# A change to a kernel

A Trainium2 kernel in raw Bass. Each change is traced through the code before it is run; then its result is given, and at the end why.

## The inputs

From the reference program:

~~~python
D_MODEL = 1024
BATCH = 1
SEQ = 1024
DEPTH = 1
DEC_BATCH = 8
DEC_SEQ = 1
PAST_LEN = 8192
PAGE_SIZE = 128
D_POOL = D_MODEL // 2
D_MLSTM = D_MODEL - D_POOL
POOL_WINDOWS = (2, 4, 8, 16)
POOL_GROUPS = len(POOL_WINDOWS)
POOL_GC = D_POOL // POOL_GROUPS
POOL_BUF = max(POOL_WINDOWS) - 1
NH = 4
DH = D_MLSTM // NH
MLSTM_CHUNK = 64
D_FF = 4 * D_MODEL
IN_DIM = D_POOL + 4 * D_MLSTM + 2 * NH
ALPHA = (2.0 * DEPTH) ** 0.25
BETA = (8.0 * DEPTH) ** -0.25
LN_EPS = 1e-5
kernel_name = "hymba_pool_mlstm_deepnorm_step"
_drawn_inputs = setup_inputs
def setup_inputs(seed: int = 0) -> dict:
    key = jax.random.key(seed)
    ks = jax.random.split(key, 24)
    nrm = jax.random.normal
    f32 = jnp.float32
    x_prompt = nrm(ks[0], (BATCH, SEQ, D_MODEL), f32)
    x_sample = nrm(ks[1], (DEC_BATCH, DEC_SEQ, D_MODEL), f32)
    state_pool = nrm(ks[2], (DEPTH, DEC_BATCH, POOL_BUF, D_POOL), f32)
    state_C = 0.5 * nrm(ks[3], (DEPTH, DEC_BATCH, NH, DH, DH), f32)
    state_n = 0.5 * nrm(ks[4], (DEPTH, DEC_BATCH, NH, DH), f32)
    state_m = nrm(ks[5], (DEPTH, DEC_BATCH, NH), f32)
    w_in = nrm(ks[6], (DEPTH, D_MODEL, IN_DIM), f32) * D_MODEL ** -0.5
    i_bias = 0.1 * nrm(ks[7], (DEPTH, NH), f32)
    f_bias = jnp.broadcast_to(jnp.linspace(3.0, 6.0, NH, dtype=f32), (DEPTH, NH)) + 0.1 * nrm(ks[8], (DEPTH, NH), f32)
    b_gate = jnp.concatenate([i_bias, f_bias], axis=-1)
    w_pool = nrm(ks[9], (DEPTH, POOL_GROUPS, POOL_GC, POOL_GC), f32) * POOL_GC ** -0.5
    pool_scale = 1.0 + 0.02 * nrm(ks[10], (DEPTH, D_POOL), f32)
    w_out = nrm(ks[11], (DEPTH, D_MODEL, D_MODEL), f32) * (D_MODEL ** -0.5) * BETA
    ln1_g = 1.0 + 0.02 * nrm(ks[12], (DEPTH, D_MODEL), f32)
    ln1_b = 0.02 * nrm(ks[13], (DEPTH, D_MODEL), f32)
    w_ff1 = nrm(ks[14], (DEPTH, D_MODEL, D_FF), f32) * D_MODEL ** -0.5
    b_ff1 = 0.02 * nrm(ks[15], (DEPTH, D_FF), f32)
    w_ff2 = nrm(ks[16], (DEPTH, D_FF, D_MODEL), f32) * (D_FF ** -0.5) * BETA
    b_ff2 = 0.02 * nrm(ks[17], (DEPTH, D_MODEL), f32)
    ln2_g = 1.0 + 0.02 * nrm(ks[18], (DEPTH, D_MODEL), f32)
    ln2_b = 0.02 * nrm(ks[19], (DEPTH, D_MODEL), f32)
    return {"x_prompt": x_prompt, "x_sample": x_sample,
            "state_pool": state_pool, "state_C": state_C, "state_n": state_n, "state_m": state_m,
            "w_in": w_in, "b_gate": b_gate, "w_pool": w_pool, "pool_scale": pool_scale,
            "w_out": w_out, "ln1_g": ln1_g, "ln1_b": ln1_b, "w_ff1": w_ff1, "b_ff1": b_ff1,
            "w_ff2": w_ff2, "b_ff2": b_ff2, "ln2_g": ln2_g, "ln2_b": ln2_b}
def setup_inputs(seed=0):
    import zlib
    import numpy as np
    out = dict(_drawn_inputs(seed))
    spreads = {}
    factors = {'pool_scale': 21.752,
     'ln1_g': 2.777,
     'b_ff1': 4.704,
     'b_ff2': 18.593,
     'ln2_g': 8.333,
     'ln2_b': 8.223,
     'ln1_b': 6.832}
    for name, (base, spread) in spreads.items():
        noise = np.random.default_rng([zlib.crc32(name.encode()), seed]).standard_normal(out[name].shape)
        drawn = base * np.exp(spread * noise) if base else spread * noise
        out[name] = jnp.asarray(drawn.astype(out[name].dtype))
    for name, factor in factors.items():
        out[name] = (out[name] * factor).astype(out[name].dtype)
    return out
~~~

## The kernel

This version passes the check below. Parts that the changes do not touch are left out, as marked.

~~~python
from contextlib import ExitStack
import concourse.bass as bass
from concourse import mybir
F32, F32R = mybir.dt.float32, mybir.dt.float32r
ACT = mybir.ActivationFunctionType
ALU = mybir.AluOpType
AX = mybir.AxisListType
P = 128
SEQ, NS = 1024, 8
D = 1024
KC = D // P
NT = SEQ + NS
NBLK = 3
BLK = NT // NBLK
NH, DH = 4, 128
WINDOWS = (2, 4, 8, 16)
NBUF = max(WINDOWS) - 1
NCH = SEQ // P
DFF = 4 * D
FG = 512
NG = DFF // FG
UW = 256
ALPHA = 2.0 ** 0.25
EPS = 1e-5
TILES = [(BLK * b + P * j, min(P, BLK - P * j)) for b in range(NBLK) for j in range(3)]
PROJ = [("A", 0), ("B", 0), ("A", 1), ("B", 1), ("A", 2), ("B", 2), ("A", 3), ("B", 3), ("U", 1), ("U", 0)]
U_OUT = 1 + len(PROJ)
U_FFN = U_OUT + NBLK * (D // UW)
N_GATE = NBLK
N_PROJ = N_GATE + 6 * len(PROJ)
N_OUT = N_PROJ + NBLK * KC
GATE_ROWS = 36
PAIRS = NCH // 2
def build_layer(nc, a):
    ctx = ExitStack()
    with ctx:
# ... lines 37 to 44 left out
        XROW = NT * 4
# ... lines 46 to 51 left out
        XH = at("x_hi", [P, KC, NT], o_xh, F32R)
        XL = at("x_lo", [P, KC, NT], o_xl, F32R)
        Y = at("y_acc", [P, KC, NT], o_r1)
        RAW = at("w_raw", [P, 2, KC * UW], o_raw)
        WH = at("w_hi", [P, 2, KC * UW], o_wh, F32R)
        WL = at("w_lo", [P, 2, KC * UW], o_wl, F32R)
# ... lines 58 to 60 left out
        HH = at("h_hi", [P, FG // P, NT], o_r2, F32R)
        HL = at("h_lo", [P, FG // P, NT], o_r2 + 4 * XROW, F32R)
        XNAT = at("x_nat_all", [P, len(TILES), D], o_r1)
# ... lines 64 to 67 left out
        RC = row("gate_rows", 0)
# ... lines 69 to 76 left out
        ONES = put("ones", [P, P])
        CST = put("const_T", [P, 92])
        BC = put("bc_cols", [P, 4, NH, NS])
        COLS = put("gate_cols", [P, NCH, 4, NH])
        SM = put("sample_qkv", [P, 3, NH, NS])
        ST = put("sample_tmp", [P, 10, NH, NS])
        US = put("u_last", [P, 4, NBUF + NS])
        NO = put("n_out", [P, 36])
        WSUM = put("win_state", [P, 4, NS])
        SMALL = put("small", [P, 64])
        INV = put("inv_count", [P, 16])
        TAIL = SMALL[:, 49:64]
        LNT = put("ln_stats", [P, 2, 20])
        o_lay = cur[0]
        E = put("decay", [P, 2, P])
        PT = put("probs", [P, 2, P])
        KW = put("k_weighted", [P, 2, P])
        QI = put("q_inter", [P, 2, P])
        HN = put("h_nat", [P, 2, P])
        VA = put("v_aug", [P, 2, DH + 1])
        CA = put("state_ring", [P, 3, DH + 1])
# ... lines 98 to 100 left out
        RBL = put("rows_lo", [P, NT], F32R)
        SEL = put("select", [P, 2, NH, P], F32R)
# ... lines 103 to 107 left out
        RT = at("relu", [P, 2, BLK], o_lay + 4096)
        SQ = at("relu_sq", [P, 2, BLK], o_lay + 4096 + 2 * BLK * 4)
        assert R["relu_sq"] <= o_xn
        XN = at("x_nat", [P, 2, D], o_xn)
        RS = at("res_nat", [P, 2, D], o_xn + 8192)
        GB = at("ln2_gb", [P, 2, D], o_xn)
        OUT = [at("out0", [P, D], o_xn + 8192), at("out1", [P, D], o_xn + 12288), at("out2", [P, D], o_lay)]
        UN = at("u_nat", [P, 4 * P], o_xn)
        NN = at("n_nat", [P, P], o_xn + 2048)
        bank = [ctx.enter_context(nc.psum_tensor(f"bank{i}", [P, 512], F32)) for i in range(8)]
        B_, S_, T_, D_, N_ = bank[3:8]
        def sem(name):
            return ctx.enter_context(nc.semaphore(name))
        raw_in = [sem("raw_in0"), sem("raw_in1")]
        hi_done, lo_done = sem("hi_done"), sem("lo_done")
        gemm_done, gemm_read = sem("gemm_done"), sem("gemm_read")
        x_in = [sem(f"x_in{b}") for b in range(NBLK)]
        small_in, bias_in, consts = sem("small_in"), sem("bias_in"), sem("consts")
        xT_ready, x_hi, x_lo = sem("xT_ready"), sem("x_hi_done"), sem("x_lo_done")
        stT_ready, stT_read = sem("stT_ready"), sem("stT_read")
        act_row, dve_row = sem("act_row"), sem("dve_row")
        colT, colT_read = sem("colT"), sem("colT_read")
# ... lines 130 to 134 left out
        C_ready, den_ready, r_ready, y_ready = sem("C_ready"), sem("den_ready"), sem("r_ready"), sem("y_ready")
        ncol_ready, state_out = sem("ncol_ready"), sem("state_out")
        c_in, prod_ready, smp_num = sem("c_in"), sem("prod_ready"), sem("smp_num")
        smp, smp_y, smp_n = sem("smp_step"), sem("smp_y"), sem("smp_n")
        kvs_T, kvs_read, vm_ready, outer_ready = sem("kvs_T"), sem("kvs_read"), sem("vm_ready"), sem("outer_ready")
        C_new, c_out = sem("C_new"), sem("c_out")
        win_step, pooled, mixed, mixed_read = sem("win_step"), sem("pooled"), sem("mixed"), sem("mixed_read")
        nat_T, nat_read, nat_out, outs = sem("nat_T"), sem("nat_read"), sem("nat_out"), sem("outs")
        cat_hi, cat_lo = sem("cat_hi"), sem("cat_lo")
        xn_in = [sem("xn_in0"), sem("xn_in1")]
        mixT_ready, res_done, ln_dve, ln_sqrt, ln_norm = (
            sem("mixT_ready"), sem("res_done"), sem("ln_dve"), sem("ln_sqrt"), sem("ln_norm"))
        nT_ready, xv_ready, x1_hi, x1_lo, x1_acc = (
# ... lines 148 to 154 stand in the diff
        block = ctx.enter_context(nc.Block())
        def wslot(t, s):
            return t[:, s % 2, :].rearrange("p (k n) -> p k n", k=KC)
        def wslot2(t, s):
            return t[:, s % 2, :].rearrange("p (k n) -> p k n", k=FG // P)
        def gslot(t):
            return t[:, 0, 0:KC * GATE_ROWS].rearrange("p (k n) -> p k n", k=KC)
        def blk(b):
            return slice(BLK * b, BLK * (b + 1))
# ... lines 164 to 167 left out
        G1, B1, B2, PS, BF = 0, 8, 16, 24, 28
        n0T = CST[:, 60:92].rearrange("p (b h) -> p h b", h=NH)
        pr, sa = slice(0, SEQ), slice(SEQ, NT)
        raw_count = [0, 0]
        RAW_AT = []
        for u in range(U_FFN):
            raw_count[u % 2] += 32 if 1 <= u <= 8 else 16
# ... lines 175 to 180 stand in the diff
            t0, n = TILES[t]
            np_ = min(n, SEQ - t0)
            parts = [(tile[0:np_, :], dram_p[0, t0:t0 + np_, :])]
            if np_ < n:
                parts.append((tile[np_:n, :], dram_s[:, 0, :]))
# ... lines 186 to 190 left out
        def arrived(t, n_slots):
            return 16 * (t // n_slots + 1 + (t == len(TILES) - 1))
        def pair(p):
            h, j = p // PAIRS, p % PAIRS
            return h, j, slice(2 * P * j, 2 * P * (j + 1))
        def gap_pair(u, i):
            gap = 6 * (u - 3) + i
            return (gap % 3, gap // 3) if gap >= 0 else (None, None)
# ... lines 199 to 204 stand in the diff
                token_dma(sp, XNAT[0:TILES[t][1], t, :], a["x_prompt"], a["x_sample"], t, True, x_in[0])
            with nc.allow_non_contiguous_dma(reason="eight gate columns"):
                sp.dma_start(wslot(RAW, 0)[:, :, 0:2 * NH], w_in_v[:, :, 2560:2568]).then_inc(raw_in[0], 16)
            for t in range(3, len(TILES)):
                token_dma(sp, XNAT[0:TILES[t][1], t, :], a["x_prompt"], a["x_sample"], t, True, x_in[t // 3])
            for u in range(1, U_OUT):
                kind, j = PROJ[u - 1]
                if u >= 2:
                    sp.wait_ge(lo_done, u - 1)
                slot = wslot(RAW, u)
                if kind == "U":
                    sp.dma_start(slot, w_in_v[:, :, UW * j:UW * (j + 1)]).then_inc(raw_in[u % 2], 16)
# ... lines 217 to 250 left out
        def _(pool):
# ... lines 252 to 311 left out
            for t in range(len(TILES)):
                for x in ((0, 1) if t == 0 else (t + 1,)):
                    if x < len(TILES):
                        if x >= 2:
                            pool.wait_ge(res_done, x - 1)
                        token_dma(pool, XN[0:TILES[x][1], x % 2, :], a["x_prompt"], a["x_sample"], x, True, xn_in[x % 2])
# ... lines 318 to 320 left out
                if t % 3 == 2:
                    x1_hi_part(pool, t)
            pool.wait_ge(res_done, len(TILES))
            for i, name in enumerate(("ln2_g", "ln2_b")):
# ... lines 325 to 331 stand in the diff
            pool.wait_ge(state_out, 16 * NH)
        @block.scalar
        def _(act):
            A = nc.scalar.activation
            r = 0
            for name, n in (("ln1_g", 8), ("ln1_b", 8), ("b_ff2", 8), ("pool_scale", 4), ("b_ff1", 32)):
# ... lines 338 to 342 left out
            with nc.allow_non_contiguous_dma(reason="a few words"):
                act.dma_start(SMALL[0:NH, 0:1], a["b_gate"][0:1, 0:NH].rearrange("a h -> h a")).then_inc(bias_in, 16)
                act.dma_start(SMALL[0:NH, 1:2], a["b_gate"][0:1, NH:2 * NH].rearrange("a h -> h a")).then_inc(bias_in, 16)
                act.dma_start(SMALL[0:NH, 8:16], a["state_m"][0].rearrange("b h -> h b")).then_inc(bias_in, 16)
            def split_hi(u):
                act.wait_ge(raw_in[u % 2], RAW_AT[u])
                if u >= 2:
                    act.wait_ge(gemm_done, outputs_to(u - 2))
                if u == 0:
                    act.wait_ge(dve_row, ROW_PAD)
                    A(gslot(WH)[:, :, 0:NH], wslot(RAW, 0)[:, :, 0:NH], ACT.Copy)
                    A(gslot(WH)[:, :, 32:32 + NH], wslot(RAW, 0)[:, :, NH:2 * NH], ACT.Copy).then_inc(hi_done, 1)
                else:
                    A(WH[:, u % 2, :], RAW[:, u % 2, :], ACT.Copy).then_inc(hi_done, 1)
# ... lines 357 to 407 left out
            def decay_and_v(p):
# ... lines 409 to 412 left out
                for i in range(2):
                    A(E[:, i, :], B_[:, P * i:P * (i + 1)], ACT.Exp,
                      bias=COLS[:, 2 * j + i, 0, h:h + 1]).then_inc(E_ready, 1)
# ... lines 416 to 426 left out
            for u in range(1, U_OUT):
                split_hi(u + 1)
# ... lines 429 to 431 left out
                for i in range(6):
                    evac(u, i)
                    part, p = gap_pair(u, i)
                    if part == 0:
# ... lines 436 to 456 stand in the diff
                act.wait_ge(ln_dve, 4 * t + 2)
                A(LNT[0:n, q, 15:16], LNT[0:n, q, 14:15], ACT.Sqrt).then_inc(ln_sqrt, 1)
            def x1_T(t):
                n = TILES[t][1]
                act.wait_ge(nT_ready, t + 1)
                if t:
                    act.wait_ge(x1_acc, t)
                else:
                    act.wait_ge(vm_ready, 8)
                    act.wait_ge(outer_ready, 8)
                for f in range(KC):
                    A(XV[:, f, 0:n], (T_, D_)[f // 4][:, P * (f % 4):P * (f % 4) + n], ACT.Identity,
# ... lines 469 to 476 stand in the diff
                    A(UN[0:NBUF + NS, :], B_[0:NBUF + NS, :], ACT.Copy).then_inc(nat_read, 1)
                    act.wait_ge(kvs_T, 1)
# ... lines 479 to 526 stand in the diff
                A(LNT[0:n, q, 15:16], LNT[0:n, q, 14:15], ACT.Sqrt).then_inc(l2_sqrt, 1)
                act.wait_ge(l2_dve, 4 * t + 4)
                if t >= 3:
                    act.wait_ge(out_done[t % 3], 16 * (t // 3))
                for half in range(2):
                    A(OUT[t % 3][0:n, 512 * half:512 * (half + 1)], bank[(6, 0)[q] + half][0:n, :], ACT.Identity,
                      bias=LNT[0:n, q, 17:18], scale=LNT[0:n, q, 16:17]).then_inc(l2_norm, 1)
        @block.vector
        def _(dve):
            V = nc.vector
            stt = V.scalar_tensor_tensor
            def split_lo(u):
                dve.wait_ge(hi_done, u + 1)
                if u == 0:
                    raw, hi, lo = wslot(RAW, 0), gslot(WH).bitcast(F32), gslot(WL)
                    V.tensor_tensor(lo[:, :, 0:NH], raw[:, :, 0:NH], hi[:, :, 0:NH], ALU.subtract)
                    V.tensor_tensor(lo[:, :, 32:32 + NH], raw[:, :, NH:2 * NH], hi[:, :, 32:32 + NH],
                                    ALU.subtract).then_inc(lo_done, 1)
                else:
                    V.tensor_tensor(WL[:, u % 2, :], RAW[:, u % 2, :], WH[:, u % 2, :].bitcast(F32),
                                    ALU.subtract).then_inc(lo_done, 1)
# ... lines 548 to 699 left out
            for u in range(1, U_OUT):
# ... lines 701 to 705 left out
                if u == 9:
                    dve.wait_ge(smp_kept, 3 * NH)
                    V.tensor_tensor(ST[:, 0, :, :], q_s, k_s, ALU.mult)
                    step(V.tensor_tensor(ST[:, 2, :, :], q_s, iw_s, ALU.mult))
                    V.tensor_tensor(ST[:, 1, :, :], n0T, ST[:, 2, :, :], ALU.mult).then_inc(prod_ready, 1)
                    V.memset(TA[:, 0:8], 0.0)
                    win(V.memset(TB[:, 0:8], 0.0))
                for i in range(6):
                    part, p = gap_pair(u, i)
                    if part is not None:
                        (att1, att2, att3)[part](p)
# ... lines 717 to 728 stand in the diff
            V.tensor_tensor(Y[:, 4:8, sa], Y[:, 4:8, sa], num, ALU.mult).then_inc(smp_y, 1)
            V.tensor_tensor(ST[:, 0, :, :], k_s, dw_s, ALU.mult)
            V.tensor_tensor(ST[:, 8, :, :], v_s, dw_s, ALU.mult).then_inc(smp_n, 1)
# ... lines 732 to 741 stand in the diff
                    dve.wait_ge(outer_ready, i - 1)
                V.tensor_tensor(VM[0:32, i % 2, :, :], KVN[0:32, 1:2, :].to_broadcast([32, 4, P]),
                                IDN[0:32, 4 * i:4 * i + 4].rearrange("p (a o) -> p a o", o=1).to_broadcast([32, 4, P]),
                                ALU.mult).then_inc(vm_ready, 1)
            def new_C(i):
                dve.wait_ge(outer_ready, i + 1)
                for x in range(4):
                    h, s = (4 * i + x) // NS, (4 * i + x) % NS
                    stt(C0[:, h, s, :], C0[:, h, s, :], BC[:, 1, h, s:s + 1], (B_, N_)[i % 2][:, P * x:P * (x + 1)],
                        ALU.mult, ALU.add).then_inc(C_new, 1)
# ... lines 752 to 763 left out
            def ln1_a(t):
                n, q = TILES[t][1], t % 2
                dve.wait_ge(xn_in[q], arrived(t, 2))
                dve.wait_ge(mixT_ready, t + 1)
                if t >= 2:
                    dve.wait_ge(nT_ready, t - 1)
                for half in range(2):
                    cs = slice(512 * half, 512 * (half + 1))
                    last = stt(RS[0:n, q, cs], XN[0:n, q, cs], ALPHA, (B_, S_)[half][0:n, :], ALU.mult, ALU.add)
                last.then_inc(res_done, 1)
                dve.wait_ge(res_done, t + 1)
                layer_norm_numbers(RS[0:n, q, 0:512], RS[0:n, q, 512:1024], t, ln_dve, ln_aggr, ln_sqrt)
            def ln1_b(t):
                t0, n = TILES[t]
                dve.wait_ge(x1_hi, t + 1)
                V.tensor_tensor(XL[:, :, t0:t0 + n], XV[:, :, 0:n], XH[:, :, t0:t0 + n].bitcast(F32),
                                ALU.subtract).then_inc(x1_lo, 1)
                stt(Y[:, :, t0:t0 + n], XV[:, :, 0:n], ALPHA, CST[:, B2:B2 + 8].rearrange("p (k o) -> p k o", o=1)
# ... lines 782 to 792 stand in the diff
                    if j < 3:
# ... lines 794 to 849 stand in the diff
                return nc.tensor.matmul(out, lhsT, rhs, start=start, stop=stop, skip_group_check=True)
# ... lines 851 to 888 stand in the diff
                    pe.wait_ge(P_ready, p)
                    if p >= 2:
                        pe.wait_ge(y_ready, p - 1)
                    for i in range(2):
                        last = tr(S_[:, 256 + P * i:256 + P * (i + 1)], HN[:, i, :])
                    if p == NPAIR:
                        last.then_inc(s_ready, 1)
# ... lines 896 to 898 left out
                h, j, cs = pair(p)
                kT, qT, vT = QKV[h % 2][:, 1, :], QKV[h % 2][:, 0, :], QKV[h % 2][:, 2, :]
                for g in range(2):
                    mm(B_[:, 256 * g:256 * (g + 1)], SEL[:, g, h, :], RBH[:, cs], True, False)
                    last = mm(B_[:, 256 * g:256 * (g + 1)], SEL[:, g, h, :], RBL[:, cs], False, True)
                last.then_inc(bc_ready, 1)
                for i in range(2):
                    c = slice(P * (2 * j + i), P * (2 * j + i + 1))
                    last = mm(S_[:, P * i:P * (i + 1)], kT[:, c], qT[:, c])
# ... lines 908 to 913 left out
            def att2(p):
# ... lines 915 to 917 left out
                for i in range(2):
                    last = mm(D_[:, 129 * i:129 * (i + 1)], KW[:, i, :], VA[:, i, :])
                last.then_inc(dC_ready, 1)
            def att3(p):
# ... lines 922 to 927 left out
                for i in range(2):
                    c = 2 * j + i
                    out = N_[:, 129 * i:129 * (i + 1)]
                    last = mm(out, PT[:, i, :], VA[:, i, :], True, c == 0)
                    if c:
                        last = mm(out, QI[:, i, :], CA[:, c % 3, :], False, True)
                if p >= NPAIR - NH:
                    s = p - (NPAIR - NH)
                    if s == 0:
                        pe.wait_ge(c_in, 16 * NH)
                        pe.wait_ge(prod_ready, 1)
                        mm(N_[:, 300:364], ONES[:, :], ST[:, 0:2, :, :].rearrange("p a h b -> p (a h b)"))
                    for b in range(NS):
                        last = mm(N_[:, 264 + b:265 + b], C0[:, s, b, :], ST[:, 2, s, b:b + 1])
# ... lines 942 to 955 stand in the diff
                for i in range(6):
# ... lines 957 to 962 stand in the diff
            att1(NPAIR)
            for i, g in enumerate((3, 2, 1, 0)):
                pe.wait_ge(pooled, i + 1)
                for b in range(NBLK):
                    if i == 0:
                        pe.wait_ge(gemm_read, N_PROJ - 2 + b)
                    else:
                        pe.wait_ge(mixed_read, 3 * (i - 1) + b + 1)
                    mm(bank[b][:, 0:BLK], WP[:, g, :], Y[:, g, blk(b)]).then_inc(mixed, 1)
            def outer(i):
                pe.wait_ge(vm_ready, i + 1)
                if i >= 2:
                    pe.wait_ge(C_new, 4 * (i - 1))
                mm((B_, N_)[i % 2][:, :], KVN[0:32, 0, :],
                   VM[0:32, i % 2, :, :].rearrange("p a n -> p (a n)")).then_inc(outer_ready, 1)
            def mix_T(t):
                t0, n = TILES[t]
                pe.wait_ge(gemm_read, N_PROJ + KC * (t // 3 + 1))
                if t:
                    pe.wait_ge(res_done, t)
                else:
                    pe.wait_ge(C_new, 32)
                for f in range(KC):
                    last = tr((B_, S_)[f // 4][0:n, P * (f % 4):P * (f % 4 + 1)], Y[:, f, t0:t0 + n])
                last.then_inc(mixT_ready, 1)
            def norm_T(t):
                t0, n = TILES[t]
                pe.wait_ge(ln_norm, t + 1)
                if t:
                    pe.wait_ge(xv_ready, KC * t)
                for f in range(KC):
                    last = tr((T_, D_)[f // 4][:, P * (f % 4):P * (f % 4) + n], RS[0:n, t % 2, P * f:P * (f + 1)])
                last.then_inc(nT_ready, 1)
# ... lines 996 to 1006 stand in the diff
                                last = tr(B_[0:NBUF + NS, P * g:P * (g + 1)], US[:, g, :])
                            last.then_inc(nat_T, 1)
                            pe.wait_ge(smp_n, 2)
                            pe.wait_ge(ncol_ready, NH)
# ... lines 1011 to 1065 stand in the diff
def kernel(**inputs):
    import numpy as _np
    import concourse.bacc as _bacc
    from concourse import mybir as _mybir
# ... lines 1070 to 1081 left out
~~~

## The check

Each version is built for the chip and then run in the instruction-level simulator with its race detector on. The run must end, and the outputs must be finite and agree with the reference within bounds. A version can fail by a data race, a semaphore race, a deadlock, NaN or inf, wrong values, a read of memory that it has not written, or a refusal by the build. The simulator fills memory that was never written with NaN and refuses most reads of bytes that still belong to an earlier tile. The race detector takes semaphore waits and drains, with what follows from them, as order. Queue order serves between TensorE's matmuls and transposes, except in the row-tile case below; on another engine it does not order a compute instruction's write after an earlier compute instruction's read, whatever the distance. It also counts as data races, when nothing orders them, two engines on one PSUM bank and 32-partition quadrant, reads included; two matmuls from different row tiles of one tiling mode into one bank and quadrant; and two Pool instructions in which different Q7 cores both read or both write the same 16 partitions, the cores being counted from each operand's start partition. A wait on an engine's compute instruction covers its earlier compute instructions. Most reads of SBUF or PSUM bytes last written under another tensor's name are refused, padding included.

## Change 1, to the kernel above

~~~diff
--- before.py
+++ after.py
@@ -148,7 +148,7 @@
             sem("nT_ready"), sem("xv_ready"), sem("x1_hi"), sem("x1_lo"), sem("x1_acc"))
         bf_ready, sq_done, h_hi, h_lo = sem("bf_ready"), sem("sq_done"), sem("h_hi"), sem("h_lo")
         down_done, down_read = sem("down_done"), sem("down_read")
-        ln_aggr, l2_aggr = sem("ln_aggr"), sem("l2_aggr")
+        ln_aggr, l2_aggr, l2_pool = sem("ln_aggr"), sem("l2_aggr"), sem("l2_pool")
         gb_in, l2_T, l2_dve, l2_sqrt, l2_norm, l2_g, l2_b = (
             sem("gb_in"), sem("l2_T"), sem("l2_dve"), sem("l2_sqrt"), sem("l2_norm"), sem("l2_g"), sem("l2_b"))
         out_done = [sem(f"out_done{i}") for i in range(3)]
@@ -175,6 +175,7 @@
             RAW_AT.append(raw_count[u % 2])
         def outputs_to(u):
             return N_GATE + 6 * u if u < U_OUT else N_PROJ + 2 * (u - U_OUT + 1)
+        RAW_AT.append(raw_count[U_FFN % 2] + 16)
         def ffn_raw(i):
             return raw_count[(U_FFN + i) % 2] + 16 * (i // 2 + 1)
         def token_dma(eng, tile, dram_p, dram_s, t, to_sbuf, s):
@@ -199,6 +200,8 @@
         UCH = {(9, 0): 3, (9, 1): 2, (10, 0): 1, (10, 1): 0}
         ROW_PAD, ROW_INV, ROW_M, ROW_NEGM, ROW_Z, ROW_A, ROW_W, ROW_LO, ROW_RX = 1, 2, 6, 7, 8, 9, 10, 11, 12
         NPAIR = NH * PAIRS
+        LN1_LAST = {1: ((0, 7),), 2: ((1, 6),), 3: ((0, 8),), 4: ((1, 7),), 6: ((1, 8),)}
+        LN2_EARLY = {9: 0, 11: 1, 13: 2, 17: 3, 19: 4, 21: 5}
         @block.sync
         def _(sp):
             for t in range(3):
@@ -325,7 +328,12 @@
                 pool.dma_start(GB[:, i, :], a[name][0:1, :].to_broadcast([P, D])).then_inc(gb_in, 16)
             pool.wait_ge(gb_in, 32)
             for t, (t0, n) in enumerate(TILES):
-                pool.wait_ge(l2_g, t + 1)
+                if t < 6:
+                    pool.wait_ge(l2_norm, 2 * t + 2)
+                    G.tensor_tensor(OUT[t % 3][0:n, :], OUT[t % 3][0:n, :], GB[0:n, 0, :], ALU.mult).then_inc(l2_pool, 1)
+                    pool.wait_ge(l2_pool, t + 1)
+                else:
+                    pool.wait_ge(l2_g, t - 5)
                 G.tensor_tensor(OUT[t % 3][0:n, :], OUT[t % 3][0:n, :], GB[0:n, 1, :], ALU.add).then_inc(l2_b, 1)
             pool.wait_ge(outs, 16 * 3)
             pool.wait_ge(c_out, 16 * NH)
@@ -436,21 +444,31 @@
                         decay_and_v(p)
                     elif part == 2:
                         divide(p)
+            def cat_hi_part(b, heads):
+                ks = slice(4, 8) if heads else slice(0, 4)
+                if heads and b == 0:
+                    act.wait_ge(y_ready, NPAIR)
+                if heads and b == NBLK - 1:
+                    act.wait_ge(smp_y, 1)
+                if not heads:
+                    act.wait_ge(mixed_read, 10 + b)
+                A(XH[:, ks, blk(b)], Y[:, ks, blk(b)], ACT.Copy).then_inc(cat_hi, 1)
             for i, g in enumerate((3, 2, 1, 0)):
+                if i == 2:
+                    cat_hi_part(0, True)
                 for b in range(NBLK):
                     act.wait_ge(mixed, 3 * i + b + 1)
                     A(Y[:, g, blk(b)], bank[b][:, 0:BLK], ACT.Copy, scale=CST[:, PS + g:PS + g + 1]).then_inc(mixed_read, 1)
-            act.wait_ge(mixed_read, 12)
-            act.wait_ge(y_ready, NPAIR)
-            act.wait_ge(smp_y, 1)
-            for b in range(NBLK):
-                A(XH[:, :, blk(b)], Y[:, :, blk(b)], ACT.Copy).then_inc(cat_hi, 1)
+            cat_hi_part(0, False)
+            for b in (1, 2):
+                cat_hi_part(b, True)
+                cat_hi_part(b, False)
             def mix_evac(u, f):
                 b, j = (u - U_OUT) // 4, (u - U_OUT) % 4
                 n = N_PROJ + 2 * (u - U_OUT) + f
                 act.wait_ge(gemm_done, n + 1)
                 if f == 0 and j == 0:
-                    act.wait_ge(cat_lo, b + 1)
+                    act.wait_ge(cat_lo, 2 * b + 2)
                 A(Y[:, 2 * j + f, blk(b)], bank[n % 3][:, 0:BLK], ACT.Copy).then_inc(gemm_read, 1)
             def ln1_sqrt(t):
                 n, q = TILES[t][1], t % 2
@@ -469,8 +487,7 @@
                       scale=CST[:, G1 + f:G1 + f + 1], bias=CST[:, B1 + f:B1 + f + 1]).then_inc(xv_ready, 1)
             for u in range(U_OUT, U_FFN):
                 b, j = (u - U_OUT) // 4, (u - U_OUT) % 4
-                if u + 1 < U_FFN:
-                    split_hi(u + 1)
+                split_hi(u + 1)
                 mix_evac(u, 0)
                 if u == U_OUT:
                     act.wait_ge(nat_T, 1)
@@ -479,48 +496,50 @@
                     A(KVN[0:32, :, :], T_[0:32, 0:256].rearrange("p (i n) -> p i n", i=2), ACT.Copy).then_inc(kvs_read, 1)
                     act.wait_ge(nat_T, 2)
                     A(NN[0:36, :], D_[0:36, 0:P], ACT.Copy).then_inc(nat_read, 1)
-                if b:
-                    t = 3 * (b - 1) + j
-                    if j < 3:
-                        ln1_sqrt(t)
-                    if j >= 1:
-                        x1_T(t - 1)
+                if b and j < 3:
+                    ln1_sqrt(3 * (b - 1) + j)
                 mix_evac(u, 1)
-            for t in range(6, 9):
-                ln1_sqrt(t)
-                if t > 6:
-                    x1_T(t - 1)
-            x1_T(8)
+                if b and j >= 1:
+                    x1_T(3 * (b - 1) + j - 1)
+            def ffn_hi(g, i):
+                s = U_FFN + i
+                act.wait_ge(raw_in[s % 2], g * 32 + ffn_raw(i))
+                if i < 2:
+                    act.wait_ge(down_done, g * 24 + (20, 24)[i])
+                else:
+                    act.wait_ge(gemm_done, g * 12 + (N_OUT + (10, 12)[i - 2]))
+                A(WH[:, s % 2, :], RAW[:, s % 2, :], ACT.Copy).then_inc(hi_done, 1)
+            def hidden(g, i):
+                n, c = N_OUT + i, i % 4
+                act.wait_ge(gemm_done, g * 12 + (n + 1))
+                act.wait_ge(h_hi, g * 12 + (i + 1))
+                A(RT[:, i % 2, :], bank[n % 3][:, 0:BLK], ACT.Relu,
+                  bias=SMALL[:, 4 + c:5 + c]).then_inc(gemm_read, 1)
+                act.wait_ge(gemm_read, g * 12 + (n + 1))
+                act.wait_ge(h_lo, g * 12 + (i + 1))
+                A(SQ[:, i % 2, :], RT[:, i % 2, :], ACT.Square).then_inc(sq_done, 1)
+            def mlp_step(g, between=None, last=False):
+                A(SMALL[:, 4:8], CST[:, bass.ds(g * 4 + BF, 4)], ACT.Copy).then_inc(bf_ready, 1)
+                ffn_hi(g, 1)
+                act.wait_ge(bf_ready, g + 1)
+                for i in range(12):
+                    if i == 10:
+                        ffn_hi(g, 2)
+                    hidden(g, i)
+                    if between:
+                        between(i)
+                ffn_hi(g, 3)
+                if not last:
+                    ffn_hi(g + 1, 0)
+            def last_ln1(i):
+                for kind, t in LN1_LAST.get(i, ()):
+                    (ln1_sqrt, x1_T)[kind](t)
             act.wait_ge(state_out, 16 * NH)
-            with act.Fori(0, NG) as g:
-                def ffn_hi(i):
-                    s = U_FFN + i
-                    act.wait_ge(raw_in[s % 2], g * 32 + ffn_raw(i))
-                    if i < 2:
-                        act.wait_ge(down_done, g * 24 + 12 * (i + 1))
-                    else:
-                        act.wait_ge(gemm_done, g * 12 + (N_OUT + 6 * (i - 1)))
-                    A(WH[:, s % 2, :], RAW[:, s % 2, :], ACT.Copy).then_inc(hi_done, 1)
-                def hidden(i):
-                    n = N_OUT + i
-                    c = 2 * (i // 6) + i % 2
-                    act.wait_ge(gemm_done, g * 12 + (n + 1))
-                    act.wait_ge(h_hi, g * 12 + (i + 1))
-                    A(RT[:, i % 2, :], bank[n % 3][:, 0:BLK], ACT.Relu,
-                      bias=SMALL[:, 4 + c:5 + c]).then_inc(gemm_read, 1)
-                    act.wait_ge(gemm_read, g * 12 + (n + 1))
-                    act.wait_ge(h_lo, g * 12 + (i + 1))
-                    A(SQ[:, i % 2, :], RT[:, i % 2, :], ACT.Square).then_inc(sq_done, 1)
-                A(SMALL[:, 4:8], CST[:, bass.ds(g * 4 + BF, 4)], ACT.Copy).then_inc(bf_ready, 1)
-                ffn_hi(0)
-                ffn_hi(1)
-                act.wait_ge(bf_ready, g + 1)
-                for i in range(6):
-                    hidden(i)
-                ffn_hi(2)
-                for i in range(6, 12):
-                    hidden(i)
-                ffn_hi(3)
+            ln1_sqrt(6)
+            mlp_step(0, last_ln1)
+            with act.Fori(1, NG - 1) as g:
+                mlp_step(g)
+            mlp_step(NG - 1, last=True)
             for t, (t0, n) in enumerate(TILES):
                 q = t % 2
                 act.wait_ge(l2_dve, 4 * t + 2)
@@ -717,12 +736,18 @@
                     if u >= 9 and i in (3, 5):
                         window(UCH[u, i // 4], N_GATE + 6 * (u - 1) + (3 if i == 3 else 6))
             gate_h(NPAIR - 1)
+            def cat_lo_part(b, heads):
+                ks = slice(4, 8) if heads else slice(0, 4)
+                dve.wait_ge(cat_hi, 2 * b + (1 if heads else 2))
+                V.tensor_tensor(XL[:, ks, blk(b)], Y[:, ks, blk(b)], XH[:, ks, blk(b)].bitcast(F32),
+                                ALU.subtract).then_inc(cat_lo, 1)
             s_, nq, num = ST[:, 5, :, :], ST[:, 6, :, :], ST[:, 7, :, :]
             step(V.tensor_tensor(s_, s_, dw_s, ALU.mult))
             V.tensor_tensor(ST[:, 3, :, :], s_, v_s, ALU.mult)
             step(V.tensor_tensor(nq, nq, s_, ALU.add))
             V.tensor_tensor(num, num, ST[:, 3, :, :], ALU.add)
             step(V.tensor_tensor(ST[:, 4, :, :], nq, em_s, ALU.max))
+            cat_lo_part(0, True)
             step(stt(nq, nq, -1.0, ST[:, 4, :, :], ALU.mult, ALU.max))
             step(V.reciprocal(ST[:, 4, :, :], nq))
             step(V.tensor_tensor(num, num, ST[:, 4, :, :], ALU.mult))
@@ -732,10 +757,10 @@
             NO_s = NO[:, 0:32].rearrange("p (h b) -> p h b", h=NH)
             step(V.tensor_tensor(NO_s, n0T, iw_s, ALU.mult))
             V.tensor_tensor(NO_s, NO_s, ST[:, 0, :, :], ALU.add).then_inc(smp_n, 1)
-            for b in range(NBLK):
-                dve.wait_ge(cat_hi, b + 1)
-                V.tensor_tensor(XL[:, :, blk(b)], Y[:, :, blk(b)], XH[:, :, blk(b)].bitcast(F32),
-                                ALU.subtract).then_inc(cat_lo, 1)
+            cat_lo_part(0, False)
+            for b in (1, 2):
+                cat_lo_part(b, True)
+                cat_lo_part(b, False)
             def vmask(i):
                 dve.wait_ge(kvs_read, 1)
                 if i >= 2:
@@ -782,11 +807,13 @@
                     .to_broadcast([P, KC, n]), ALU.mult, ALU.add).then_inc(x1_acc, 1)
             for u in range(U_OUT, U_FFN):
                 b, j = (u - U_OUT) // 4, (u - U_OUT) % 4
-                if u + 1 < U_FFN:
-                    split_lo(u + 1)
+                if u == U_OUT:
+                    vmask(0)
+                split_lo(u + 1)
                 if b == 0:
                     for i in (2 * j, 2 * j + 1):
-                        vmask(i)
+                        if i < 7:
+                            vmask(i + 1)
                         new_C(i)
                 else:
                     t = 3 * (b - 1) + j
@@ -794,56 +821,68 @@
                         ln1_a(t)
                     if j >= 1:
                         ln1_b(t - 1)
-            for t in range(6, 9):
-                ln1_a(t)
-                if t > 6:
-                    ln1_b(t - 1)
-            ln1_b(8)
-            dve.wait_ge(x1_acc, 9)
             dve.sem_inc(h_hi, 2)
             dve.sem_inc(h_lo, 2)
             dve.sem_inc(down_read, 3)
-            with dve.Fori(0, NG) as g:
-                def ffn_lo(i):
-                    s = U_FFN + i
-                    dve.wait_ge(hi_done, g * 4 + (s + 1))
-                    V.tensor_tensor(WL[:, s % 2, :], RAW[:, s % 2, :], WH[:, s % 2, :].bitcast(F32),
-                                    ALU.subtract).then_inc(lo_done, 1)
-                def hidden(i):
-                    c, b = 2 * (i // 6) + i % 2, i % 6 // 2
-                    dve.wait_ge(sq_done, g * 12 + (i + 1))
-                    V.tensor_tensor(HH[:, c, blk(b)], RT[:, i % 2, :], RT[:, i % 2, :], ALU.mult).then_inc(h_hi, 1)
-                    dve.wait_ge(h_hi, g * 12 + (i + 3))
-                    V.tensor_tensor(HL[:, c, blk(b)], SQ[:, i % 2, :], HH[:, c, blk(b)].bitcast(F32),
-                                    ALU.subtract).then_inc(h_lo, 1)
-                def add_down(i):
-                    o, b = 4 * (i // 12) + i % 4, i % 12 // 4
-                    dve.wait_ge(down_done, g * 24 + (24 + i + 1))
-                    V.tensor_tensor(Y[:, o, blk(b)], Y[:, o, blk(b)], bank[3 + i % 3][:, 0:BLK], ALU.add).then_inc(down_read, 1)
-                ffn_lo(0)
-                ffn_lo(1)
-                for i in range(6):
-                    hidden(i)
-                ffn_lo(2)
-                for i in range(6, 12):
-                    hidden(i)
-                ffn_lo(3)
-                for i in range(24):
-                    add_down(i)
-            def scale2(t):
-                n = TILES[t][1]
-                dve.wait_ge(l2_norm, 2 * t + 2)
-                V.tensor_tensor(OUT[t % 3][0:n, :], OUT[t % 3][0:n, :], GB[0:n, 0, :], ALU.mult).then_inc(l2_g, 1)
-            dve.wait_ge(gb_in, 32)
-            for t in range(len(TILES)):
+            dve.wait_ge(c_out, 16 * NH)
+            def ffn_lo(g, i):
+                s = U_FFN + i
+                dve.wait_ge(hi_done, g * 4 + (s + 1))
+                V.tensor_tensor(WL[:, s % 2, :], RAW[:, s % 2, :], WH[:, s % 2, :].bitcast(F32),
+                                ALU.subtract).then_inc(lo_done, 1)
+            def hidden(g, i):
+                c, b = i % 4, i // 4
+                dve.wait_ge(sq_done, g * 12 + (i + 1))
+                V.tensor_tensor(HH[:, c, blk(b)], RT[:, i % 2, :], RT[:, i % 2, :], ALU.mult).then_inc(h_hi, 1)
+                dve.wait_ge(h_hi, g * 12 + (i + 3))
+                V.tensor_tensor(HL[:, c, blk(b)], SQ[:, i % 2, :], HH[:, c, blk(b)].bitcast(F32),
+                                ALU.subtract).then_inc(h_lo, 1)
+            def add_down(g, m):
+                o, b = m % 8, m // 8
+                dve.wait_ge(down_done, g * 24 + (24 + m + 1))
+                V.tensor_tensor(Y[:, o, blk(b)], Y[:, o, blk(b)], bank[3 + m % 3][:, 0:BLK], ALU.add).then_inc(down_read, 1)
+            def mlp_step(g, between=None, after=None):
+                ffn_lo(g, 1)
+                for i in range(12):
+                    if i == 10:
+                        ffn_lo(g, 2)
+                    hidden(g, i)
+                    if between:
+                        between(i)
+                ffn_lo(g, 3)
+                for m in range(24):
+                    if m == 20 and after is None:
+                        ffn_lo(g + 1, 0)
+                    add_down(g, m)
+                    if after:
+                        after(m)
+            def last_ln1(i):
+                for kind, t in LN1_LAST.get(i, ()):
+                    (ln1_a, ln1_b)[kind](t)
+            def ln2_numbers(t):
                 n, q = TILES[t][1], t % 2
                 dve.wait_ge(l2_T, t + 1)
                 if t >= 2:
                     dve.wait_ge(l2_norm, 2 * (t - 1))
                 layer_norm_numbers(bank[(6, 0)[q]][0:n, :], bank[(6, 0)[q] + 1][0:n, :], t, l2_dve, l2_aggr, l2_sqrt)
-                if t:
-                    scale2(t - 1)
-            scale2(len(TILES) - 1)
+            def ln2_gain(t):
+                n = TILES[t][1]
+                dve.wait_ge(l2_norm, 2 * t + 2)
+                V.tensor_tensor(OUT[t % 3][0:n, :], OUT[t % 3][0:n, :], GB[0:n, 0, :], ALU.mult).then_inc(l2_g, 1)
+            def early_ln2(m):
+                if m in LN2_EARLY:
+                    ln2_numbers(LN2_EARLY[m])
+            ln1_a(6)
+            mlp_step(0, last_ln1)
+            with dve.Fori(1, NG - 1) as g:
+                mlp_step(g)
+            mlp_step(NG - 1, after=early_ln2)
+            dve.wait_ge(gb_in, 32)
+            for t in (6, 7, 8):
+                ln2_numbers(t)
+                if t > 6:
+                    ln2_gain(t - 1)
+            ln2_gain(8)
         @block.tensor
         def _(pe):
             def mm(out, lhsT, rhs, start=True, stop=True):
@@ -851,38 +890,48 @@
             def tr(out, in_):
                 n = in_.shape[0]
                 return nc.tensor.transpose(out, in_, IDN[0:n, 0:n])
-            def split_product(out, w_hi, w_lo, x_hi_, x_lo_, nk):
-                for k in range(nk):
-                    mm(out, w_hi(k), x_hi_(k), k == 0, False)
+            def split_product(out, w_hi, w_lo, x_hi_, x_lo_, ks, before=None):
+                for i, k in enumerate(ks):
+                    if before:
+                        before(k)
+                    mm(out, w_hi(k), x_hi_(k), i == 0, False)
                     mm(out, w_hi(k), x_lo_(k), False, False)
-                    last = mm(out, w_lo(k), x_hi_(k), False, k == nk - 1)
+                    last = mm(out, w_lo(k), x_hi_(k), False, i == len(ks) - 1)
                 return last
+            def x_block(b):
+                pe.wait_ge(x_in[b], 16 * (3 + (b == NBLK - 1)))
+                for s in range(6 * b, 6 * b + 6):
+                    t, half = s // 2, s % 2
+                    n = TILES[t][1]
+                    if s >= 4:
+                        pe.wait_ge(x_lo, s - 3)
+                    for k in range(4):
+                        last = tr(bank[3 + s % 4][:, P * k:P * k + n],
+                                  XNAT[0:n, t, P * (4 * half + k):P * (4 * half + k + 1)])
+                    last.then_inc(xT_ready, 1)
+            def gates(b):
+                pe.wait_ge(x_lo, 6 * b + 6)
+                split_product(bank[b][0:GATE_ROWS, 0:BLK], lambda k: gslot(WH)[:, k, :], lambda k: gslot(WL)[:, k, :],
+                              lambda k: XH[:, k, blk(b)], lambda k: XL[:, k, blk(b)], range(KC)).then_inc(gemm_done, 1)
             pe.wait_ge(consts, 1)
-            for s in range(2 * len(TILES)):
-                t, half = s // 2, s % 2
-                n = TILES[t][1]
-                if s % 6 == 0:
-                    pe.wait_ge(x_in[s // 6], 16 * (3 + (s == 12)))
-                if s >= 4:
-                    pe.wait_ge(x_lo, s - 3)
-                for k in range(4):
-                    last = tr(bank[3 + s % 4][:, P * k:P * k + n], XNAT[0:n, t, P * (4 * half + k):P * (4 * half + k + 1)])
-                last.then_inc(xT_ready, 1)
+            x_block(0)
+            x_block(1)
+            pe.wait_ge(lo_done, 1)
+            gates(0)
+            x_block(2)
+            gates(1)
+            gates(2)
             pe.wait_ge(small_in, 16 * 8)
             pe.wait_ge(x_lo, 2 * len(TILES))
             tr(B_[:, 0:92], CN[0:92, :]).then_inc(stT_ready, 1)
             for g in range(4):
                 last = tr(S_[:, P * g:P * g + NS * NBUF], SPN[0:NS * NBUF, P * g:P * (g + 1)])
             last.then_inc(stT_ready, 1)
-            pe.wait_ge(lo_done, 1)
-            for b in range(NBLK):
-                split_product(bank[b][0:GATE_ROWS, 0:BLK], lambda k: gslot(WH)[:, k, :], lambda k: gslot(WL)[:, k, :],
-                              lambda k: XH[:, k, blk(b)], lambda k: XL[:, k, blk(b)], KC).then_inc(gemm_done, 1)
-            def unit_product(u, f, b, n):
+            def unit_product(u, f, b, n, ks=range(KC), before=None):
                 pe.wait_ge(gemm_read, n - 2)
                 cs = slice(P * f, P * (f + 1))
                 return split_product(bank[n % 3][:, 0:BLK], lambda k: wslot(WH, u)[:, k, cs], lambda k: wslot(WL, u)[:, k, cs],
-                                     lambda k: XH[:, k, blk(b)], lambda k: XL[:, k, blk(b)], KC)
+                                     lambda k: XH[:, k, blk(b)], lambda k: XL[:, k, blk(b)], ks, before)
             def att1(p):
                 if p:
                     pe.wait_ge(hn_ready, 2 * p)
@@ -942,14 +991,6 @@
                 last.then_inc(num_ready, 1)
             for u in range(1, U_OUT):
                 pe.wait_ge(lo_done, u + 1)
-                if u == 2:
-                    pe.wait_ge(dve_row, ROW_RX)
-                    pe.wait_ge(stT_read, 2)
-                    for i in range(2):
-                        for c in range(4):
-                            last = tr((T_, D_)[i][:, P * c:P * (c + 1)], RC[:, P * (4 * i + c):P * (4 * i + c + 1)])
-                        last.then_inc(colT, 1)
-                    mm(N_[:, 0:P], ONES[:, :], ST[:, 0:4, :, :].rearrange("p a h b -> p (a h b)")).then_inc(colT, 1)
                 if u == 3:
                     pe.wait_ge(colT_read, 3)
                     pe.wait_ge(consts, 4)
@@ -957,6 +998,14 @@
                     n = N_GATE + 6 * (u - 1) + i
                     f = UCH[u, i // 3] % 2 if u >= 9 else i // 3
                     unit_product(u, f, i % 3, n).then_inc(gemm_done, 1)
+                    if u == 2 and i == 1:
+                        pe.wait_ge(dve_row, ROW_RX)
+                        pe.wait_ge(stT_read, 2)
+                        for x in range(2):
+                            for c in range(4):
+                                last = tr((T_, D_)[x][:, P * c:P * (c + 1)], RC[:, P * (4 * x + c):P * (4 * x + c + 1)])
+                            last.then_inc(colT, 1)
+                        mm(N_[:, 0:P], ONES[:, :], ST[:, 0:4, :, :].rearrange("p a h b -> p (a h b)")).then_inc(colT, 1)
                     part, p = gap_pair(u, i)
                     if part is not None:
                         (att1, att2, att3)[part](p)
@@ -996,11 +1045,13 @@
             for u in range(U_OUT, U_FFN):
                 b, j = (u - U_OUT) // 4, (u - U_OUT) % 4
                 pe.wait_ge(lo_done, u + 1)
-                if j == 0:
-                    pe.wait_ge(cat_lo, b + 1)
+                def operands(k, b=b):
+                    if k in (0, 4):
+                        pe.wait_ge(cat_lo, 2 * b + (1 if k else 2))
                 for f in range(2):
                     n = N_PROJ + 2 * (u - U_OUT) + f
-                    unit_product(u, f, b, n).then_inc(gemm_done, 1)
+                    unit_product(u, f, b, n, (4, 5, 6, 7, 0, 1, 2, 3),
+                                 operands if j == f == 0 else None).then_inc(gemm_done, 1)
                     if b == 0:
                         if u == U_OUT and f == 0:
                             for g in range(4):
@@ -1011,55 +1062,66 @@
                             tr(T_[0:32, 0:P], SM[:, 1, :, :].rearrange("p h b -> p (h b)"))
                             tr(T_[0:32, P:2 * P], ST[:, 8, :, :].rearrange("p h b -> p (h b)")).then_inc(kvs_T, 1)
                             tr(D_[0:36, 0:P], NO[:, :]).then_inc(nat_T, 1)
+                        else:
                             pe.wait_ge(nat_read, 1)
-                        outer(2 * j + f)
-                    elif f == 0:
+                            outer(2 * j + f - 1)
+                    else:
                         t = 3 * (b - 1) + j
-                        if j >= 1:
+                        if b == 1 and j == f == 0:
+                            outer(7)
+                        if f == 0 and j < 3:
+                            mix_T(t)
+                        elif f == 1 and j >= 1:
                             norm_T(t - 1)
-                        if j < 3:
-                            mix_T(t)
             mix_T(6)
-            norm_T(6)
-            mix_T(7)
-            norm_T(7)
-            mix_T(8)
-            norm_T(8)
-            pe.wait_ge(x1_lo, 9)
             pe.sem_inc(down_done, 24)
-            with pe.Fori(0, NG) as g:
-                for i in range(2):
-                    s = U_FFN + i
-                    pe.wait_ge(lo_done, g * 4 + (s + 1))
-                    for b in range(NBLK):
-                        for f in range(2):
-                            n = N_OUT + 6 * i + 2 * b + f
-                            pe.wait_ge(gemm_read, g * 12 + (n - 2))
-                            cs = slice(P * f, P * (f + 1))
-                            split_product(bank[n % 3][:, 0:BLK], lambda k: wslot(WH, s)[:, k, cs],
-                                                 lambda k: wslot(WL, s)[:, k, cs], lambda k: XH[:, k, blk(b)],
-                                                 lambda k: XL[:, k, blk(b)], KC).then_inc(gemm_done, 1)
-                for i in range(2):
-                    s = U_FFN + 2 + i
-                    pe.wait_ge(lo_done, g * 4 + (s + 1))
-                    for b in range(NBLK):
-                        if i == 0:
-                            pe.wait_ge(h_lo, g * 12 + (2 + 6 + 2 * b + 2))
-                        for o in range(4):
-                            m = 12 * i + 4 * b + o
-                            pe.wait_ge(down_read, g * 24 + (m + 1))
-                            cs = slice(P * o, P * (o + 1))
-                            split_product(bank[3 + m % 3][:, 0:BLK], lambda k: wslot2(WH, s)[:, k, cs],
-                                                 lambda k: wslot2(WL, s)[:, k, cs], lambda k: HH[:, k, blk(b)],
-                                                 lambda k: HL[:, k, blk(b)], FG // P).then_inc(down_done, 1)
-            pe.wait_ge(down_read, 3 + 24 * NG)
-            for t, (t0, n) in enumerate(TILES):
+            def mlp_step(g, between=None, after=None):
+                for i in range(12):
+                    b, s, f = i // 4, U_FFN + i % 4 // 2, i % 2
+                    n, cs = N_OUT + i, slice(P * f, P * (f + 1))
+                    if i in (0, 2):
+                        pe.wait_ge(lo_done, g * 4 + (s + 1))
+                    if between and f == 0 and i % 4 == 0:
+                        pe.wait_ge(x1_lo, 3 * (b + 1))
+                    pe.wait_ge(gemm_read, g * 12 + (n - 2))
+                    split_product(bank[n % 3][:, 0:BLK], lambda k: wslot(WH, s)[:, k, cs], lambda k: wslot(WL, s)[:, k, cs],
+                                  lambda k: XH[:, k, blk(b)], lambda k: XL[:, k, blk(b)], range(KC)).then_inc(gemm_done, 1)
+                    if between:
+                        between(i)
+                for m in range(24):
+                    b, s, o = m // 8, U_FFN + 2 + m % 8 // 4, m % 4
+                    cs = slice(P * o, P * (o + 1))
+                    if m in (0, 4):
+                        pe.wait_ge(lo_done, g * 4 + (s + 1))
+                    if m % 8 == 0:
+                        pe.wait_ge(h_lo, g * 12 + (2 + 4 * (b + 1)))
+                    pe.wait_ge(down_read, g * 24 + (m + 1))
+                    split_product(bank[3 + m % 3][:, 0:BLK], lambda k: wslot2(WH, s)[:, k, cs],
+                                  lambda k: wslot2(WL, s)[:, k, cs], lambda k: HH[:, k, blk(b)],
+                                  lambda k: HL[:, k, blk(b)], range(FG // P)).then_inc(down_done, 1)
+                    if after:
+                        after(m)
+            def last_ln1(i):
+                for kind, t in LN1_LAST.get(i, ()):
+                    (mix_T, norm_T)[kind](t)
+            def sum_T(t):
+                t0, n = TILES[t]
                 q = t % 2
+                pe.wait_ge(down_read, 3 + 24 * (NG - 1) + KC * (t // 3 + 1))
                 if t >= 2:
                     pe.wait_ge(l2_norm, 2 * (t - 1))
                 for f in range(KC):
                     last = tr(bank[(6, 0)[q] + f // 4][0:n, P * (f % 4):P * (f % 4 + 1)], Y[:, f, t0:t0 + n])
                 last.then_inc(l2_T, 1)
+            def early_ln2(m):
+                if m in LN2_EARLY:
+                    sum_T(LN2_EARLY[m])
+            mlp_step(0, last_ln1)
+            with pe.Fori(1, NG - 1) as g:
+                mlp_step(g)
+            mlp_step(NG - 1, after=early_ln2)
+            for t in (6, 7, 8):
+                sum_T(t)
 _OUTS = [("y_prompt", (1, 1024, 1024)), ("y_sample", (8, 1, 1024)), ("pool_p", (1, 1, 15, 512)),
          ("C_p", (1, 1, 4, 128, 128)), ("n_p", (1, 1, 4, 128)), ("m_p", (1, 1, 4)), ("pool_s", (1, 8, 15, 512)),
          ("C_s", (1, 8, 4, 128, 128)), ("n_s", (1, 8, 4, 128)), ("m_s", (1, 8, 4))]
~~~

### Trace

1. Hunks in order.
- New semaphore `l2_pool`. `RAW_AT` gains an entry for unit `U_FFN`. New tables `LN1_LAST`, `LN2_EARLY`.
- Pool: for t < 6 it does the LN2 gain on `OUT[t % 3]` itself.
- ACT: `XH` copies split into head and pool halves (`cat_hi` 1..6), the first moved before pooling evacuation i = 2. `split_hi(u + 1)` now reaches `U_FFN`. The FFN is peeled into g = 0, 1..6 and 7, block-major, with LN1 tiles 6..8 inside g = 0.
- DVE: `cat_lo` halves, `vmask` one ahead, a `c_out` wait, the peeled FFN, early LN2.
- PE: gate products interleaved with x transposes; `colT` work moved after u = 2, i = 1; out-projection k order 4..7, 0..3 with split `cat_lo` waits; `outer` one later; peeled FFN; `sum_T` inside g = 7.

2. Constants: `U_OUT` = 11, `U_FFN` = 23, `N_PROJ` = 63, `N_OUT` = 87. The new `RAW_AT[23]` is `raw_count[1] + 16`, equal to `ffn_raw(0)`. `split_hi(23)` waits `outputs_to(21)` = 63 + 22 = 85, and slot 1 was last read by u = 21, whose outputs end at count 85. It closes.

3. FFN weight slots. s = 23 and 25 use slot 1; 24 and 26 use slot 0. Is s = 24 written too early at g = 0? `down_done` 24 comes from a sequencer increment, which by the Trainium skill's PSUM page does not prove that earlier matmuls finished. But ACT has already passed `mix_evac(22, 1)`, which waits `gemm_done` 87, the last reader of slot 0.
For s = 25, slot 1's up-products are i = 0, 1, 4, 5, 8, 9, covered by `N_OUT + 10`. For s = 26 the wait is `N_OUT + 12`. For the next group's s = 23, m = 16..19 are the last slot 1 readers; 24 prior + 20 gives (g + 1)*24 + 20. All close.

4. FFN buffers. `hidden(g, i)` on ACT waits `h_hi` at i + 1 with 2 added in advance, so DVE's item i - 2 is done. i runs 0..11 with c = i % 4 and b = i // 4. PE at m = 0, 8, 16 waits `h_lo` for 4, 8, 12 items. `Y` uses o = m % 8, b = m // 8 consistently with the PE order. In g = 0, up block 2 waits `x1_lo` 9; `norm_T(8)` is issued after i = 6, before i = 8, so no cycle appears there.

5. Early LN2 banks. `sum_T(1)` after m = 11 writes banks 0 and 1, last filled by i = 9 and 10. Could ACT still be reading them? m = 3 waits for `add_down(0)`, which follows DVE `hidden(11)`, which waits `sq_done` 12, which follows ACT's Relu. Ordered. `sum_T(0)` after m = 9 needs adds 0..7, all available. `sum_T(2)` after m = 13 waits `l2_norm` 2, which needs DVE's numbers for tile 0 after `add_down(9)`; no cycle. Pool multiplies after `l2_norm` 2t + 2 and waits on its own `l2_pool` before adding, so that also closes.

6. Gates on PE. `gates(0)` now waits `lo_done` 1 before `x_block(2)` is issued. If ACT or DVE did unit 0's split only after all 18 x parts, this would hang. The lines placing `split_hi(0)` and `split_lo(0)` are left out, so this stays undecided.

7. `cat_hi` and `cat_lo` counts. ACT order is (0, heads) = 1, (0, pool) = 2, (1, heads) = 3, up to 6. DVE waits 2b + 1 or 2b + 2, matching. The pool half waits `mixed_read` 10 + b, the count of g = 0 in block b. The last head block waits `smp_y`; its columns 688..1031 include the samples. ACT reaches its first part after `mixed` 6, and DVE takes `cat_lo_part(0, True)` before producing `smp_y`, needed only for block 2. Operand readiness closes.

8. The out-projection also needs its PSUM bank. What frees bank 0 before n = 63? The pooling matmuls write `bank[b][:, 0:BLK]`, and ACT reads them with `A(Y[:, g, blk(b)], bank[b][:, 0:BLK], ...)`, incrementing `mixed_read`. By hand on PE:
- i = 3 (g = 0): b = 0 waits `mixed_read` 7, b = 1 waits 8, b = 2 waits 9. The three matmuls give `mixed` 10, 11, 12.
- ACT's read of bank 0 for i = 3 follows `mixed` 10 and gives `mixed_read` 10.
- The next PE work is u = 11: `pe.wait_ge(lo_done, 12)`, then `unit_product` with n = 63, bank 63 % 3 = 0.

9. Each wait in front of that write:
- `lo_done` 12 comes from `split_lo(11)`, called in the u = 10 projection iteration, before this pooling.
- `gemm_read` ≥ 61 counts gate and projection evacuations only; pooling evacuations use another semaphore.
- `operands(4)` waits `cat_lo` ≥ 2*0 + 1 = 1.

`cat_lo` 1 is DVE's subtract after `cat_hi` 1. ACT issues `cat_hi_part(0, True)` at the top of i = 2, after evacuations i = 0 and 1. It therefore proves at most `mixed_read` 6. PE itself has `mixed_read` 9 from the pooling waits. Neither reaches 10.

10. Could the old code's order survive through another path? Previously `pe.wait_ge(cat_lo, b + 1)` followed ACT copies placed after `mixed_read` 12, so the same wait freed all three banks. Now only `operands(0)`, with `cat_lo` ≥ 2, carries that order, and k = 0 comes fifth. The matmuls for k = 4..7, beginning with `start` true, write bank 0 before it. The Trainium skill's PSUM page says that a TensorE write and a ScalarE read on one bank and quadrant must be kept apart by semaphore. PE queue order orders the i = 3 matmul before n = 63, but not ACT's read between them.

11. Extent: n = 64 in bank 1 follows `operands(0)`. `cat_hi` 2 is issued after ACT's whole pooling loop, so banks 1 and 2 are safe. Later blocks have `gemm_read` n - 2 against `mix_evac`. Only n = 63 in bank 0 is exposed. If PE gets ahead, the last pooling result of block 0 is overwritten as well.

12. Remaining: the moved `colT` work still precedes u = 3, which waits `colT_read` 3. `outer(0..6)` run at the seven later f positions and `outer(7)` at b = 1, before `mix_T(0)` asks for `C_new` 32; DVE's `vmask` runs one ahead, consistently.

13. Weighing: the unordered bank 0 pair exists on every schedule, since no wait chain reaches `mixed_read` 10. The gate interleave could hang only through unprinted placement. The forecast is a data race: PE's first out-projection matmul into bank 0 against ACT's read of the last pooling product there.

Verdict before the run: it fails with a data race (chance of passing: 6 in 100).

### Result

The version failed with a data race.

~~~text
PsumBankConflict: PSUM bank conflict (core 0): PE WRITE(bank0) and the earlier Activation READ(bank0) both use PSUM bank 0, partitions 0-31, and nothing orders them: the earlier instruction is Activation instruction #209 and engine PE is only synchronized with Activation instructions through #208.
Prior Instruction I-873 : ACT Activation wait:S[mixed]>=10 out=[dt.float32@y_acc_51_set:[[8256, 128], [1, 344]]] in=[dt.float32@bank0_set:[[512, 128], [1, 344]], 0, dt.float32@const_T_74_set+24:[[92, 128], [1, 1]], 0] func=ActivationFunctionType.Copy  update:S[mixed_read]++1
Current Instruction I-5074 :  PE Matmult wait:S[cat_lo]>=1 out=[dt.float32@bank0_set:[[512, 128], [1, 344]]] in=[dt.float32r@x_hi_49_set+4128:[[8256, 128], [1, 344]], dt.float32r@w_hi_53_set+3072:[[4096, 128], [1, 128]]] start_tensor_calc=True stop_tensor_calc=False tile_size=(128, 128) tile_position=(0, 0) 
~~~

## Trying a fix

Steps 8 to 10 found this fault. The earlier instruction, `mixed`>=10, is ACT's last pooling read of bank 0, #209; `cat_lo`>=1 takes PE only through #208. The first out-projection product needs `mixed_read` 10; `operands(0)` already covers banks 1 and 2.

~~~diff
--- before.py
+++ after.py
@@ -1046,4 +1046,6 @@
                 b, j = (u - U_OUT) // 4, (u - U_OUT) % 4
                 pe.wait_ge(lo_done, u + 1)
+                if u == U_OUT:
+                    pe.wait_ge(mixed_read, 10)
                 def operands(k, b=b):
                     if k in (0, 4):
~~~

ACT raises `mixed_read` to 10 with the read of bank 0 itself, so the wait orders the `start` matmul after it. That read needs only `mixed` 10, already issued by PE, so no cycle arises, and later increments follow the counted one. The split operand waits stay. The failing run got past the gate products, which eases step 6. The peeled FFN may still hide a fault where `XV` and the offset `o_r2` of `HH` lie in left-out lines. Chance of passing: 83 in 100.

The patched version passed the check.

The pass confirms that the wait closes the bank 0 race and that neither the interleaved gates nor the peeled FFN fails the check; the patched version was not run on a chip. The patch cures the fault, keeps the split operand waits and gives up only the overlap that was itself the race. "Needs only `mixed` 10" is false: ACT's queue also puts `y_ready` at `NPAIR` before that read. That "`cat_lo`>=1 takes PE only through #208" is false too: that wait reaches only the `XH` copy issued before the i = 2 evacuations, and #208 is the read that raises `mixed_read` to 9, for which PE waits before its last pooling matmul. No other place needs mending.

## Why change 1 failed

A TensorE write and a ScalarE read of one PSUM bank and quadrant need a semaphore between them, by the check's text and the PSUM page of the Trainium skill. Before the change, `pe.wait_ge(cat_lo, b + 1)` stood before the first product, and ACT's copies followed `act.wait_ge(mixed_read, 12)`. A chip could be harmed as well: an overlap raises PSUM_COLLISION and spoils reads, and a late read takes overwritten data. Whether they overlap there is not run.

The trace in hindsight. The forecast was right, by the true cause. Steps 8 to 10 decided it, and recounted, all three hold. Step 11's limit to n = 63 also holds, as `cat_hi` 2 follows ACT's whole pooling loop.

Step 1 is false in "LN1 tiles 6..8 inside g = 0": `ln1_sqrt(6)`, `ln1_a(6)` and `mix_T(6)` stand before the g = 0 `mlp_step`. No verdict rests on it.

Step 6 rested on left-out lines; the patched version's pass settles that doubt, since the gate interleave does not hang. In step 9 the place of `split_lo(11)` also rests on left-out DVE lines.

To carry over. When a wait is split so that a product can start on its first ready operands, check what else the old wait ordered: here the last ACT read of the PSUM bank that the first matmul overwrites, which no wait left in front of that matmul covered.
